# Rotary-embedding instruction order and semaphores on the Vector engine, and the set-up of the running-minimum column before the score reduction

A Trainium2 kernel in raw Bass, reviewed for correctness before it was run.

## The reference

~~~python
import jax, jax.numpy as jnp
from jax import lax
import numpy as np
D_MODEL = 1024
BATCH = 1
SEQ = 512
DEPTH = 2
N_MIXERS = 2
HEAD_DIM = 64
N_HEADS = D_MODEL // HEAD_DIM
DILATED_GROUPS = ((128, 1), (512, 4), (2048, 16))
N_GROUPS = len(DILATED_GROUPS)
ROPE_THETA = 500000.0
ROPE_DIM = HEAD_DIM // 4
BLK = 64
CONV_WIDTH = 3
FFN_HIDDEN = -(-8 * D_MODEL // (3 * 256)) * 256
NORM_EPS = 1e-6
NEG_INF = -1e30
kernel_name = "hybrid_dilated_attn_shortconv_adaln_encoder"
def rms_norm(x, g):
    xf = x.astype(jnp.float32)
    r = lax.rsqrt(jnp.mean(xf * xf, axis=-1, keepdims=True) + NORM_EPS)
    return (xf * r).astype(x.dtype) * g
def modulate(h, shift, scale):
    return h * (1 + scale) + shift
def rope_partial(x, pos):
    half = ROPE_DIM // 2
    inv = ROPE_THETA ** (-jnp.arange(half, dtype=jnp.float32) * (2.0 / ROPE_DIM))
    ang = pos.astype(jnp.float32)[:, None] * inv[None, :]
    cos = jnp.cos(ang)[None, :, None, :]
    sin = jnp.sin(ang)[None, :, None, :]
    xr = x[..., :ROPE_DIM].astype(jnp.float32)
    x1, x2 = xr[..., :half], xr[..., half:]
    rot = jnp.concatenate([x1 * cos - x2 * sin, x2 * cos + x1 * sin], axis=-1).astype(x.dtype)
    return jnp.concatenate([rot, x[..., ROPE_DIM:]], axis=-1)
def banded_window_attention(q, k, v, half_window):
    N, L, H, Dh = q.shape
    nb = -(-L // BLK)
    Lp = nb * BLK
    qb = jnp.pad(q, ((0, 0), (0, Lp - L), (0, 0), (0, 0))).reshape(N, nb, BLK, H, Dh)
    def neighbourhood(t):
        t = jnp.pad(t, ((0, 0), (BLK, Lp - L + BLK), (0, 0), (0, 0))).reshape(N, nb + 2, BLK, H, Dh)
        return jnp.concatenate([t[:, :-2], t[:, 1:-1], t[:, 2:]], axis=2)
    kb, vb = neighbourhood(k), neighbourhood(v)
    qpos = jnp.arange(nb)[:, None] * BLK + jnp.arange(BLK)[None, :]
    kpos = jnp.arange(nb)[:, None] * BLK - BLK + jnp.arange(3 * BLK)[None, :]
    kp = kpos[:, None, :]
    mask = (jnp.abs(qpos[:, :, None] - kp) <= half_window) & (kp >= 0) & (kp < L)
    s = jnp.einsum('nbqhd,nbkhd->nbhqk', qb, kb, preferred_element_type=jnp.float32) * (Dh ** -0.5)
    s = jnp.where(mask[None, :, None], s, NEG_INF)
    m = jnp.max(s, axis=-1, keepdims=True)
    p = jnp.exp(s - m)
    l = jnp.sum(p, axis=-1, keepdims=True)
    o = jnp.einsum('nbhqk,nbkhd->nbqhd', p.astype(v.dtype), vb, preferred_element_type=jnp.float32)
    o = o / jnp.transpose(l, (0, 1, 3, 2, 4))
    lse = jnp.transpose((m + jnp.log(l))[..., 0], (0, 1, 3, 2))
    o = o.reshape(N, Lp, H, Dh)[:, :L]
    lse = lse.reshape(N, Lp, H)[:, :L]
    return o, lse
def dilated_attention(q, k, v, dilation, half_window):
    B, S, H, Dh = q.shape
    L = S // dilation
    def split(t):
        return t.reshape(B, L, dilation, H, Dh).transpose(0, 2, 1, 3, 4).reshape(B * dilation, L, H, Dh)
    o, lse = banded_window_attention(split(q), split(k), split(v), half_window)
    o = o.reshape(B, dilation, L, H, Dh).transpose(0, 2, 1, 3, 4).reshape(B, S, H, Dh)
    lse = lse.reshape(B, dilation, L, H).transpose(0, 2, 1, 3).reshape(B, S, H)
    return o, lse
def dilated_mixture_mixer(h, w_qkv, w_o, pos):
    B, S, _ = h.shape
    qkv = (h @ w_qkv).reshape(B, S, N_GROUPS, 3, N_HEADS, HEAD_DIM)
    outs, lses = [], []
    for g, (window, dil) in enumerate(DILATED_GROUPS):
        q = rope_partial(qkv[:, :, g, 0], pos)
        k = rope_partial(qkv[:, :, g, 1], pos)
        o, lse = dilated_attention(q, k, qkv[:, :, g, 2], dil, window // (2 * dil))
        outs.append(o)
        lses.append(lse)
    wts = jax.nn.softmax(jnp.stack(lses, axis=0), axis=0)
    o = jnp.einsum('gbsh,gbshd->bshd', wts, jnp.stack(outs, axis=0))
    return o.reshape(B, S, D_MODEL).astype(h.dtype) @ w_o
def short_conv_mixer(h, w_in, conv_w, w_out):
    b_gate, c_gate, u = jnp.split(h @ w_in, 3, axis=-1)
    z = lax.conv_general_dilated(
        c_gate * u, conv_w[:, None, :], window_strides=(1,),
        padding=[((CONV_WIDTH - 1) // 2, (CONV_WIDTH - 1) // 2)],
        dimension_numbers=('NWC', 'WIO', 'NWC'), feature_group_count=D_MODEL)
    return (b_gate * z) @ w_out
def swiglu_ffn(h, w_in, w_out):
    g, u = jnp.split(h @ w_in, 2, axis=-1)
    return (jax.nn.silu(g) * u) @ w_out
def setup_inputs(seed: int = 0) -> dict:
    key = jax.random.key(seed)
    ks = jax.random.split(key, 16)
    D, F = D_MODEL, FFN_HIDDEN
    n_a = (DEPTH + N_MIXERS - 1) // N_MIXERS
    n_b = DEPTH // N_MIXERS
    nrm = lambda k, shape, fan: jax.random.normal(k, shape, jnp.float32) * (fan ** -0.5)
    return {
        "x": jax.random.normal(ks[0], (BATCH, SEQ, D), jnp.float32),
        "c": jax.random.normal(ks[1], (BATCH, D), jnp.float32),
        "attn_w_qkv": nrm(ks[2], (n_a, D, N_GROUPS * 3 * D), D),
        "attn_w_o": nrm(ks[3], (n_a, D, D), D),
        "conv_w_in": nrm(ks[4], (n_b, D, 3 * D), D),
        "conv_w": nrm(ks[5], (n_b, CONV_WIDTH, D), CONV_WIDTH),
        "conv_w_out": nrm(ks[6], (n_b, D, D), D),
        "ada_w": nrm(ks[7], (DEPTH, D, 6 * D), D),
        "ada_b": 0.02 * jax.random.normal(ks[8], (DEPTH, 6 * D), jnp.float32),
        "norm_mix_g": 1.0 + 0.02 * jax.random.normal(ks[9], (DEPTH, D), jnp.float32),
        "norm_ffn_g": 1.0 + 0.02 * jax.random.normal(ks[10], (DEPTH, D), jnp.float32),
        "ffn_w_in": nrm(ks[11], (DEPTH, D, 2 * F), D),
        "ffn_w_out": nrm(ks[12], (DEPTH, F, D), F),
        "final_g": 1.0 + 0.02 * jax.random.normal(ks[13], (D,), jnp.float32),
    }
def reference(x, c, attn_w_qkv, attn_w_o, conv_w_in, conv_w, conv_w_out, ada_w, ada_b,
              norm_mix_g, norm_ffn_g, ffn_w_in, ffn_w_out, final_g):
    pos = jnp.arange(x.shape[1], dtype=jnp.int32)
    cond = jax.nn.silu(c)
    for i in range(DEPTH):
        mod = (cond @ ada_w[i] + ada_b[i])[:, None, :]
        sh1, sc1, g1, sh2, sc2, g2 = jnp.split(mod, 6, axis=-1)
        h = modulate(rms_norm(x, norm_mix_g[i]), sh1, sc1)
        j = i // N_MIXERS
        if i % N_MIXERS == 0:
            y = dilated_mixture_mixer(h, attn_w_qkv[j], attn_w_o[j], pos)
        else:
            y = short_conv_mixer(h, conv_w_in[j], conv_w[j], conv_w_out[j])
        x = x + g1 * y
        h = modulate(rms_norm(x, norm_ffn_g[i]), sh2, sc2)
        x = x + g2 * swiglu_ffn(h, ffn_w_in[i], ffn_w_out[i])
    return rms_norm(x, final_g)
_drawn_inputs = setup_inputs
def setup_inputs(seed=0):
    import zlib
    import numpy as np
    out = dict(_drawn_inputs(seed))
    spreads = {}
    factors = {'norm_ffn_g': 2.885, 'norm_mix_g': 3.16, 'final_g': 2.779}
    for name, (base, spread) in spreads.items():
        noise = np.random.default_rng([zlib.crc32(name.encode()), seed]).standard_normal(out[name].shape)
        drawn = base * np.exp(spread * noise) if base else spread * noise
        out[name] = __import__('jax').numpy.asarray(drawn.astype(out[name].dtype))
    for name, factor in factors.items():
        out[name] = (out[name] * factor).astype(out[name].dtype)
    return out
~~~

## The kernel before

This version passed the check below.

Parts that the change does not touch are left out, as marked.

~~~python
from contextlib import ExitStack
import numpy as np
import concourse.bass as bass
from concourse import mybir
F32 = mybir.dt.float32
F32R = mybir.dt.float32r
ALU = mybir.AluOpType
ACT = mybir.ActivationFunctionType
AX_X = mybir.AxisListType.X
P = 128
D = 1024
S = 512
KT = D // P
F = 2816
FT = F // P
FH = FT // 2
DH = 64
GROUPS = 3
CLS = 4
EPS = 1e-6
SCALE = DH ** -0.5
NEG = -1e30
WIN = DH
WSTART = (0, 16, 48, 64)
HEAD_PAIRS = 4
BLOCKS = 8
SLAB = BLOCKS * P
RING = 3
HALF_SLABS = 36
WO0 = 2 * HALF_SLABS
FFN0 = WO0 + KT
FFN_SLABS = 2 * (2 * FH + FH)
CONV_IN = FFN0 + FFN_SLABS
CONV_OUT = CONV_IN + 3 * KT
FFN1 = CONV_OUT + KT
SLABS = FFN1 + FFN_SLABS
AJ = 512
ARING = 4
JOBS_START = 4
JOBS_L0 = 12
JOBS = 24
CHUNKS_PAIR = ((0, 1), (2,), (3,), (4, 5), (6,), (7,))
CHUNKS_FFN = tuple(tuple(divmod(c, 8) for c in range(a, b)) for a, b in ((0, 6), (6, 11), (11, 16)))
LINKS_PAIR = 29
FFO_BANK = (0, 1, 2, 3, 4, 5, 4, 5)
HID_O, HID_F0, HID_CONV, HID_F1 = 0, KT, KT + 2 * FH, 2 * KT + 2 * FH
SH1, SC1, G1, SH2, SC2, G2 = (KT * n for n in range(6))
L1 = 6 * KT
def encoder(nc, xT, cT, wstream, adaw, adab, gains, convw, masks, rope, ident, outT):
    with ExitStack() as ctx:
        start = nc.sbuf_base
        at = [(start + 63) // 64 * 64]
        def sb(name, shape, dt=F32):
            t = nc.alloc_sbuf_tensor_at(name, shape, dt, offset=at[0])
            at[0] += (4 * int(np.prod(shape[1:])) + 63) // 64 * 64
            return t
        def sem(name):
            return ctx.enter_context(nc.semaphore(name))
        x = sb("x", [P, KT, S])
        hh = sb("h_hi", [P, KT, S], F32R)
        hl = sb("h_lo", [P, KT, S], F32R)
        raw = sb("w_raw", [P, RING, SLAB])
        whi = sb("w_hi", [P, RING, SLAB], F32R)
        wlo = sb("w_lo", [P, RING, SLAB], F32R)
        aring = sb("ada_ring", [P, ARING, AJ])
        acc = sb("ada_acc", [P, AJ])
        modv = sb("mod", [P, 12 * KT])
        bias = sb("ada_bias", [P, 12 * KT])
        cond = sb("cond", [P, KT])
        gain = sb("gains", [P, 5 * KT])
        aff = sb("mod_gain", [P, 4 * KT])
        cw = sb("conv_w", [P, 3 * KT])
        ones = sb("ones", [P, P])
        idn = sb("ident", [P, P])
        rstd = sb("rstd", [P, S])
        region = at[0]
        cosT = sb("cos", [P, S])
        sinT = sb("sin", [P, S])
        mask = sb("mask", [P, CLS, S + 2 * P])
        V = sb("v", [P, GROUPS, CLS, S])
        q0 = {(a, b): sb(f"q0_{a}{b}", [P, S], F32R) for a in ("hi", "lo") for b in (0, 1)}
        k0h = sb("k0_hi", [P, S], F32R)
        k0l = sb("k0_lo", [P, S], F32R)
        qg = {(g, b): sb(f"q{g}_{b}", [P, S]) for g in (1, 2) for b in (0, 1)}
        kg = {g: sb(f"k{g}", [P, S]) for g in (1, 2)}
        ropeA = sb("rope_a", [P, S])
        ropeB = sb("rope_b", [P, S])
        Sb = sb("probs", [P, 4, S + 2 * P])
        nmax = sb("neg_max", [P, 4])
        den = sb("denom", [P, 4])
        rden = sb("denom_inv", [P, 4])
        PT0 = sb("probs_t0", [P, CLS, CLS, WIN])
        PT12 = sb("probs_t12", [P, 2, CLS, P])
        oraw = sb("o", [P, KT, S])
        assert at[0] <= nc.sbuf_usable_end, at[0]
        at[0] = region
        hidh = sb("hid_hi", [P, FH, S], F32R)
        hidl = sb("hid_lo", [P, FH, S], F32R)
        gate = sb("gate", [P, 3, S])
        cbuf = sb("conv_c", [P, S])
        cu = sb("conv_cu", [P, S + 2])
        zb = sb("conv_z", [P, S])
        sq = sb("squares", [P, KT, S])
        ssum = sb("square_sum", [P, S])
        xr = sb("x_rstd", [P, 2, S])
        hraw = sb("h_raw", [P, 2, S])
        assert at[0] <= nc.sbuf_usable_end, at[0]
        ps = ctx.enter_context(nc.psum_tensor("ps", [P, 8, 512], F32))
        flat = ps[:, :, :].rearrange("p b n -> p (b n)")
        MODB = 7
        SBANK, PTB, OB = 2, 4, 6
        raw_in = [sem(f"raw_in{i}") for i in range(RING)]
        hi_ready = sem("hi_ready")
        lo_ready = sem("lo_ready")
        slab_done = sem("slab_done")
        ada_in = [sem(f"ada_in{i}") for i in range(ARING)]
        ada_acc = sem("ada_acc")
        ada_red = sem("ada_red")
        small_in = sem("small_in")
        tables_in = sem("tables_in")
        x_in = sem("x_in")
        cond_ready = sem("cond_ready")
        setup = sem("setup")
        sq_ready = sem("sq_ready")
        ssum_ready = sem("ssum_ready")
        ssq_ready = sem("ssq_ready")
        var_ready = sem("var_ready")
        rstd_ready = sem("rstd_ready")
        xr_ready = sem("xr_ready")
        hraw_ready = sem("hraw_ready")
        hhi_ready = sem("hhi_ready")
        h_ready = sem("h_ready")
        v_done = sem("v_done")
        v_act = sem("v_act")
        v_dve = sem("v_dve")
        rope_raw = sem("rope_raw")
        rope_read = sem("rope_read")
        q0_hi = sem("q0_hi")
        qk_ready = sem("qk_ready")
        s_done = sem("s_done")
        s_read = sem("s_read")
        exp_done = sem("exp_done")
        prob_ready = sem("prob_ready")
        pt_done = sem("pt_done")
        pt0_ready = sem("pt0_ready")
        pt12_ready = sem("pt12_ready")
        pv_done = sem("pv_done")
        o_ready = sem("o_ready")
        x_upd = sem("x_upd")
        ffo_done = sem("ffo_done")
        gate_ready = sem("gate_ready")
        hid_hi = sem("hid_hi_ready")
        hid_lo = sem("hid_lo_ready")
        cpy_ready = sem("cpy_ready")
        y_raw = sem("y_raw")
        link_dve = sem("link_dve")
        link_act = sem("link_act")
        fin_ready = sem("fin_ready")
        out_done = sem("out_done")
        def wblk(t, slot, b, n=P):
            return t[:, slot, b * P:b * P + n]
        def classes(ap):
            return ap.rearrange("p (m r) -> p r m", r=CLS)
        U_WO, U_F0, U_CO = KT, 3 * KT, 4 * KT
        block = ctx.enter_context(nc.Block())
        @block.sync
        def _(sp):
            def load_slab(q, c):
                n = 3 * q + c
                if not (isinstance(n, int) and n < RING):
                    sp.wait_ge(lo_ready, n - 2)
                sp.dma_start(raw[:, c % RING, :], wstream[n]).then_inc(raw_in[c % RING], 16)
            def load_ada(job, k):
                if not (isinstance(job, int) and job == 0 and k < ARING):
                    sp.wait_ge(ada_acc, 8 * job + k - 3)
                sp.dma_start(aring[:, k % ARING, :], adaw[job, k]).then_inc(ada_in[k % ARING], 16)
            sp.dma_start(cond[:, :], cT).then_inc(small_in, 16)
            sp.dma_start(bias[:, :], adab).then_inc(small_in, 16)
            sp.dma_start(gain[:, :], gains).then_inc(small_in, 16)
            for k in range(ARING):
                load_ada(0, k)
            sp.dma_start(x[:, :, :], xT).then_inc(x_in, 16)
            for n in range(RING):
                load_slab(0, n)
            for k in range(ARING, 8):
                load_ada(0, k)
            with sp.Fori(1, JOBS_START) as job:
                for k in range(8):
                    load_ada(job, k)
            sp.dma_start(cw[:, :], convw).then_inc(tables_in, 16)
            sp.dma_start(idn[:, :], ident).then_inc(tables_in, 16)
            sp.dma_start(cosT[:, :], rope[0]).then_inc(tables_in, 16)
            sp.dma_start(sinT[:, :], rope[1]).then_inc(tables_in, 16)
            sp.dma_start(mask[:, :, :], masks).then_inc(tables_in, 16)
            with sp.Fori(0, 2) as hf:
                with sp.Fori(0, 4) as i:
                    for c in range(3):
                        load_slab(hf * 12 + i + 1, c)
                with sp.Fori(0, 4) as pr:
                    for c in range(6):
                        for k in CHUNKS_PAIR[c]:
                            load_ada(JOBS_START + hf * 4 + pr, k)
                        load_slab(hf * 12 + pr * 2 + 5, c)
            for m in range(KT):
                load_slab(WO0 // 3 + 1, m)
            for half in range(2):
                n0 = FFN0 + half * 3 * FH + RING
                with sp.Fori(0, 3) as i:
                    for t in range(3):
                        for jj, k in CHUNKS_FFN[t]:
                            load_ada(JOBS_L0 + half * 6 + i * 2 + jj, k)
                        for s in range(2):
# ... lines 213 to 243 left out
        def _(act):
            def high(q, c):
                n = 3 * q + c
                if isinstance(n, int):
                    if n >= SLABS:
                        return
                    if n >= RING:
                        act.wait_ge(slab_done, n - 2)
                else:
                    act.wait_ge(slab_done, n - 2)
                act.wait_ge(raw_in[c % RING], (q + c // RING) * 16 + 16)
# ... lines 255 to 282 left out
            with act.Fori(0, 2) as hf:
                for g in range(GROUPS):
                    for s in range(4):
                        high(hf * 12, 4 * g + s + 2)
                    for tt in (0, 1):
                        act.wait_ge(v_done, hf * 9 + 3 * g + tt + 1)
                        nc.scalar.copy(V[:, g, tt, :], ps[:, tt, :]).then_inc(v_act, 1)
                for pr in range(4):
                    for i in range(6):
# ... lines 292 to 294 left out
                        if i == 0:
                            for b in (0, 1):
                                r = slice(DH * b, DH * b + DH)
                                nc.scalar.copy(q0["hi", b][r, :].rearrange("p (r m) -> p r m", r=CLS),
                                               classes(ropeA[r, :])).then_inc(q0_hi, 1)
                        if i == 1:
                            nc.scalar.copy(k0h[:, :], ropeA[:, :]).then_inc(q0_hi, 1)
                    for u in range(10):
                        if u < 8:
                            n = hf * 32 + (8 * pr + u)
                            act.wait_ge(s_read, n + 1)
                            nc.scalar.activation(Sb[:, u % 4, :], Sb[:, u % 4, :], ACT.Exp,
                                                 bias=nmax[:, u % 4:u % 4 + 1], scale=-1.0,
                                                 accum_out=den[:, u % 4:u % 4 + 1]).then_inc(exp_done, 1)
                        if u >= 2:
# ... lines 310 to 319 left out
                    nc.scalar.copy(oraw[:, bass.ds(hf * 4 + pr, 1), :].rearrange("p a (m r) -> p (a r) m", r=CLS),
                                   ps[:, OB, :].rearrange("p (r m) -> p r m", r=CLS)).then_inc(o_ready, 1)
            for t in range(KT):
                act.wait_ge(o_ready, t + 1)
# ... lines 324 to 326 left out
            def ffn(i, base, upd):
                norm_in(i, upd)
                norm_out(i, SH2 if i == 1 else L1 + SH2)
                for half in range(2):
                    n0 = base + half * 3 * FH
                    def gated(slabs, t):
                        act.wait_ge(slab_done, slabs)
                        nc.scalar.activation(gate[:, t % 3, :], ps[:, 2 * (t % 3), :],
                                             ACT.Silu).then_inc(gate_ready, 1)
                    with act.Fori(0, 3) as it:
# ... lines 337 to 349 left out
            with act.Fori(0, KT // 2) as it:
                for t in range(2):
# ... lines 352 to 354 left out
                    act.wait_ge(y_raw, it * 2 + t)
                    nc.scalar.copy(cbuf[:, :], ps[:, 3 * t + 1, :]).then_inc(cpy_ready, 1)
            for m in range(KT):
                high(0, CONV_OUT + m + 2)
# ... lines 359 to 362 left out
        def _(dve):
            step = {"base": 0, "n": 0}
            def link(ins):
                step["n"] += 1
                ins.then_inc(link_dve, 1)
# ... lines 368 to 374 left out
            def ada_chunk(job, k):
                dve.wait_ge(ada_in[k % ARING], job * 32 + 16 * (k // ARING) + 16)
                src = aring[:, k % ARING, :]
                if k == 0:
                    dve.wait_ge(ada_red, job)
                    nc.vector.tensor_scalar(acc[:, :], src, cond[:, 0:1], None, ALU.mult).then_inc(ada_acc, 1)
                else:
                    dve.wait_ge(ada_acc, job * 8 + k)
                    nc.vector.scalar_tensor_tensor(out=acc[:, :], in0=src, scalar=cond[:, k:k + 1], in1=acc[:, :],
                                                   op0=ALU.mult, op1=ALU.add).then_inc(ada_acc, 1)
            def mod_add(job, jobs):
                dve.wait_ge(ada_red, job + jobs)
                c = bass.ds(job * 4, 4 * jobs)
                link(nc.vector.tensor_tensor(modv[:, c], ps[:, MODB, c], bias[:, c], ALU.add))
            def norm(i, vec):
                for t in range(KT):
                    dve.wait_ge(sq_ready, i * KT + t + 1)
                    if t == 0:
                        link(nc.vector.tensor_copy(ssum[:, :], sq[:, 0, :]))
                    elif t < KT - 1:
                        link(nc.vector.tensor_tensor(ssum[:, :], ssum[:, :], sq[:, t, :], ALU.add))
                    else:
                        nc.vector.tensor_tensor(ssum[:, :], ssum[:, :], sq[:, t, :],
                                                ALU.add).then_inc(ssum_ready, 1)
                if vec is not None:
                    a = slice(KT * i, KT * i + KT)
                    sc = slice(vec, vec + KT)
                    link(nc.vector.scalar_tensor_tensor(out=aff[:, a], in0=modv[:, sc], scalar=1.0,
                                                        in1=gain[:, KT * i:KT * i + KT],
                                                        op0=ALU.add, op1=ALU.mult))
                dve.wait_ge(ssq_ready, i + 1)
                link(nc.vector.tensor_scalar(ssum[:, :], ps[:, 0, :], 1.0 / D, EPS, ALU.mult, ALU.add))
                nc.vector.reciprocal(ssum[:, :], ssum[:, :]).then_inc(var_ready, 1)
                dve.wait_ge(rstd_ready, i + 1)
                for t in range(KT):
                    if vec is None:
                        if t == 0:
                            dve.wait_ge(ssum_ready, i + 1)
                        nc.vector.scalar_tensor_tensor(out=sq[:, t, :], in0=x[:, t, :],
                                                       scalar=gain[:, KT * i + t:KT * i + t + 1],
                                                       in1=rstd[:, :], op0=ALU.mult,
                                                       op1=ALU.mult).then_inc(fin_ready, 1)
                        continue
                    if i * KT + t >= 2:
                        dve.wait_ge(hraw_ready, i * KT + t - 1)
                    nc.vector.tensor_tensor(xr[:, t % 2, :], x[:, t, :], rstd[:, :], ALU.mult).then_inc(xr_ready, 1)
                    if t:
                        low_h(i, t - 1)
                if vec is not None:
                    low_h(i, KT - 1)
            def low_h(i, t):
                dve.wait_ge(hhi_ready, i * KT + t + 1)
                nc.vector.tensor_tensor(hl[:, t, :], hraw[:, t % 2, :], hh[:, t, :].bitcast(F32),
                                        ALU.subtract).then_inc(h_ready, 1)
            nc.vector.memset(ones[:, :], 1.0).then_inc(setup, 1)
            dve.wait_ge(cond_ready, 1)
            with dve.Fori(0, JOBS_START) as job:
                for k in range(8):
                    ada_chunk(job, k)
            mod_add(0, JOBS_START)
            norm(0, SC1)
            for b in (0, 1):
                r = slice(DH * (1 - b), DH * (1 - b) + DH)
                for t in (q0["hi", b], q0["lo", b], qg[1, b], qg[2, b]):
                    nc.vector.memset(t[r, :].bitcast(F32) if t in (q0["hi", b], q0["lo", b]) else t[r, :],
                                     0.0).then_inc(setup, 1)
            swap = [(j + 8) % 16 if j < 16 else j for j in range(32)]
            with dve.Fori(0, 2) as hf:
                enter(hf, HEAD_PAIRS * LINKS_PAIR)
                for g in range(GROUPS):
                    for tt in (2, 3):
                        if tt == 2:
                            dve.wait_ge(v_done, hf * 9 + 3 * g + 3)
                        else:
                            dve.wait_ge(slab_done, hf * HALF_SLABS + 4 * g + 4)
                        nc.vector.tensor_copy(V[:, g, tt, :], ps[:, tt, :]).then_inc(v_dve, 1)
                for pr in range(4):
                    job = hf * 4 + (JOBS_START + pr)
                    for i in range(6):
                        for k in CHUNKS_PAIR[i]:
                            ada_chunk(job, k)
                        g, is_k = i // 2, i % 2
                        dve.wait_ge(slab_done, hf * HALF_SLABS + (12 + 6 * pr + i + 1))
                        if pr == 0 and i == 0:
                            dve.wait_ge(tables_in, 80)
                        if i == 1 or i == 2:
                            dve.wait_ge(q0_hi, hf * 12 + (3 * pr + (2 if i == 1 else 3)))
                        link(nc.vector.stream_shuffle(ropeB[:, :], ps[:, i % 2, :], swap))
                        nc.vector.tensor_tensor(ropeA[:, :], ps[:, i % 2, :], cosT[:, :],
                                                ALU.mult).then_inc(rope_read, 1)
                        link(nc.vector.tensor_tensor(ropeB[:, :], ropeB[:, :], sinT[:, :], ALU.mult))
                        dve.wait_ge(rope_read, hf * 24 + (6 * pr + i + 1))
                        if g == 0:
                            nc.vector.tensor_tensor(ropeA[:, :], ropeA[:, :], ropeB[:, :],
                                                    ALU.add).then_inc(rope_raw, 1)
                            if is_k:
                                dve.wait_ge(q0_hi, hf * 12 + (3 * pr + 3))
                                link(nc.vector.tensor_tensor(k0l[:, :], ropeA[:, :], k0h[:, :].bitcast(F32),
                                                             ALU.subtract))
                            else:
                                for b in (0, 1):
                                    r = slice(DH * b, DH * b + DH)
                                    dve.wait_ge(q0_hi, hf * 12 + (3 * pr + b + 1))
                                    link(nc.vector.tensor_tensor(
                                        q0["lo", b][r, :].rearrange("p (r m) -> p r m", r=CLS),
                                        classes(ropeA[r, :]),
                                        q0["hi", b][r, :].bitcast(F32).rearrange("p (r m) -> p r m", r=CLS),
                                        ALU.subtract))
                        elif is_k:
                            ins = nc.vector.tensor_tensor(kg[g][:, :].rearrange("p (r m) -> p r m", r=CLS),
                                                          classes(ropeA[:, :]), classes(ropeB[:, :]), ALU.add)
                            if g == 2:
                                ins.then_inc(qk_ready, 1)
                            else:
                                link(ins)
                        else:
                            for b in (0, 1):
                                r = slice(DH * b, DH * b + DH)
                                link(nc.vector.tensor_tensor(
                                    qg[g, b][r, :].rearrange("p (r m) -> p r m", r=CLS),
                                    classes(ropeA[r, :]), classes(ropeB[r, :]), ALU.add))
                    for u in range(10):
                        if u < 8:
                            n = hf * 32 + (8 * pr + u)
                            dve.wait_ge(s_done, n + 1)
                            if u >= 4 or pr:
                                dve.wait_ge(pt_done, n - 3)
                            nc.vector.tensor_tensor_reduce(
                                Sb[:, u % 4, :], flat[:, SBANK * 512:SBANK * 512 + 768], mask[:, u % 4, :],
                                -SCALE, 3e38, ALU.add, ALU.min, nmax[:, u % 4:u % 4 + 1]).then_inc(s_read, 1)
                        if 1 <= u < 9:
                            w = u - 1
                            dve.wait_ge(exp_done, hf * 32 + (8 * pr + w + 1))
                            link(nc.vector.reciprocal(rden[:, w % 4:w % 4 + 1], den[:, w % 4:w % 4 + 1]))
                            nc.vector.tensor_scalar(Sb[:, w % 4, :], Sb[:, w % 4, :], rden[:, w % 4:w % 4 + 1],
                                                    None, ALU.mult).then_inc(prob_ready, 1)
                        if u >= 2:
                            w = u - 2
                            dve.wait_ge(pt_done, hf * 32 + (8 * pr + w + 1))
                            if w in (0, 4):
                                dve.wait_ge(pv_done, hf * 8 + (2 * pr + w // 4))
                            nc.vector.tensor_copy(PT12[:, :, w % 4, :],
                                                  ps[:, PTB + 1, 0:256].rearrange("p (g n) -> p g n", g=2)
                                                  ).then_inc(pt12_ready, 1)
                    mod_add(job, 1)
                leave(2)
            for t in range(KT):
                dve.wait_ge(hid_hi, t + 1)
                nc.vector.tensor_tensor(hl[:, t, :], oraw[:, t, :], hh[:, t, :].bitcast(F32),
                                        ALU.subtract).then_inc(hid_lo, 1)
            def residual(src, gvec, m):
                nc.vector.scalar_tensor_tensor(out=x[:, m, :], in0=src, scalar=modv[:, gvec + m:gvec + m + 1],
                                               in1=x[:, m, :], op0=ALU.mult, op1=ALU.add).then_inc(x_upd, 1)
            for m in range(KT):
                dve.wait_ge(slab_done, WO0 + m + 1)
                residual(ps[:, m % 2, :], G1, m)
            def ffn(i, base, layer, upd):
                norm(i, layer * L1 + SC2)
                for half in range(2):
                    n0 = base + half * 3 * FH
                    g0 = (HID_F1 if layer else HID_F0) + half * FH
                    gates = (2 * layer + half) * FH
                    def hidden(slabs, cnt, t, dst):
                        dve.wait_ge(slab_done, slabs)
                        dve.wait_ge(gate_ready, dst + (gates + 1))
                        gt = gate[:, t % 3, :]
                        link(nc.vector.tensor_tensor(gt, gt, ps[:, 2 * (t % 3) + 1, :], ALU.mult))
                        hi = hidh[:, bass.ds(dst, 1), :].rearrange("p a n -> p (a n)")
                        lo = hidl[:, bass.ds(dst, 1), :].rearrange("p a n -> p (a n)")
                        nc.vector.tensor_copy(hi, gt).then_inc(hid_hi, 1)
                        dve.wait_ge(hid_hi, cnt + 1)
                        nc.vector.tensor_tensor(lo, gt, hi.bitcast(F32), ALU.subtract).then_inc(hid_lo, 1)
                    with dve.Fori(0, 3) as it:
                        enter(it, 3 + (layer == 0))
                        job = it * 2 + (JOBS_L0 + half * 6)
                        for t in range(3):
                            if layer == 0:
                                for jj, k in CHUNKS_FFN[t]:
                                    ada_chunk(job + jj, k)
                            hidden(it * 6 + (n0 + 2 * t + 2), it * 3 + (g0 + t), t, it * 3 + t)
                        if layer == 0:
                            mod_add(job, 2)
                        leave(3)
                    for t in range(9, FH):
                        hidden(n0 + 2 * t + 2, g0 + t, t, t)
                    for m in range(KT):
                        if m < KT - 1:
                            dve.wait_ge(ffo_done, (2 * layer + half) * (KT - 1) + m + 1)
                        else:
                            dve.wait_ge(slab_done, n0 + 3 * FH)
                        if half:
                            dve.wait_ge(x_upd, upd + m + 1)
                        residual(ps[:, FFO_BANK[m], :], layer * L1 + G2, m)
            ffn(1, FFN0, 0, U_WO)
            norm(2, L1 + SC1)
            link(nc.vector.memset(cu[:, :], 0.0))
            with dve.Fori(0, KT // 2) as it:
                enter(it, 2 * 4)
                for t in range(2):
                    m = it * 2 + t
                    dve.wait_ge(slab_done, it * 6 + (CONV_IN + 3 * t + 3))
                    dve.wait_ge(cpy_ready, m + 1)
                    link(nc.vector.tensor_tensor(cu[:, 1:S + 1], cbuf[:, :], ps[:, 3 * t + 2, :], ALU.mult))
                    link(nc.vector.tensor_scalar(zb[:, :], cu[:, 0:S], cw[:, bass.ds(m * 3, 1)], None, ALU.mult))
                    for w in (1, 2):
                        link(nc.vector.scalar_tensor_tensor(out=zb[:, :], in0=cu[:, w:S + w],
                                                            scalar=cw[:, bass.ds(m * 3 + w, 1)], in1=zb[:, :],
                                                            op0=ALU.mult, op1=ALU.add))
                    nc.vector.tensor_tensor(zb[:, :], zb[:, :], ps[:, 3 * t, :], ALU.mult).then_inc(y_raw, 1)
                    dve.wait_ge(y_raw, m + 1)
                    hi = hidh[:, bass.ds(m, 1), :].rearrange("p a n -> p (a n)")
# ... lines 586 to 590 left out
            for m in range(KT):
                dve.wait_ge(slab_done, CONV_OUT + m + 1)
                residual(ps[:, m % 2, :], L1 + G1, m)
            ffn(3, FFN1, 1, U_CO)
            norm(4, None)
        @block.tensor
        def _(pe):
# ... lines 598 to 604 left out
            def project(q, c, bank, ah=hh, al=hl, tiles=None):
                s = slab(q, c)
                for k in range(KT):
                    if tiles is not None:
                        pe.wait_ge(tiles[0], tiles[1] + k + 1)
                    last = passes(ps[:, bank, :], wblk(whi, s, k), wblk(wlo, s, k), ah[:, k, :], al[:, k, :],
                                  k == 0, k == KT - 1)
                last.then_inc(slab_done, 1)
            def reduce_ada(job):
                pe.wait_ge(ada_acc, job * 8 + 8)
                for c in range(AJ // P):
                    last = nc.tensor.matmul(ps[:, MODB, bass.ds(job * 4 + c, 1)], acc[:, c * P:c * P + P],
                                            ones[:, 0:1], start=True, stop=True)
                last.then_inc(ada_red, 1)
            def mean_square(i):
                pe.wait_ge(ssum_ready, i + 1)
                nc.tensor.matmul(ps[:, 0, :], ones[:, :], ssum[:, :], start=True, stop=True).then_inc(ssq_ready, 1)
            def values(hf, pr, head):
                units = hf * 32 + (8 * pr + 4 * head + 4)
# ... lines 624 to 629 left out
                for g in (1, 2):
                    for r in range(CLS):
                        nc.tensor.matmul(ps[rows, OB, r * P:r * P + P], V[:, g, r, cols], PT12[:, g - 1, r, :],
                                         start=(g == 1 and r == 0), stop=False)
                out = ps[rows, OB, :].rearrange("p (r m) -> p r m", r=CLS)
                for t in range(CLS):
                    last = nc.tensor.matmul(out[:, :, WSTART[t]:WSTART[t] + WIN], V[:, 0, t, cols], PT0[:, t, :, :],
# ... lines 637 to 645 left out
            with pe.Fori(0, 2) as hf:
                for g in range(GROUPS):
                    for s in range(4):
                        sl = slab(hf * 12, 4 * g + s)
                        for tt in range(CLS):
                            if s == 0 and g:
                                if tt < 2:
                                    pe.wait_ge(v_act, hf * 6 + 2 * (g - 1) + tt + 1)
                                else:
                                    pe.wait_ge(v_dve, hf * 6 + 2 * (g - 1) + tt - 1)
                            for kk in range(2):
                                k = 2 * s + kk
                                tok = slice(tt * P, tt * P + P) if g == 0 else slice(tt, S, CLS)
                                wh = whi[:, sl, kk * 512:kk * 512 + 512]
                                wl = wlo[:, sl, kk * 512:kk * 512 + 512]
                                out = ps[:, tt, :]
                                nc.tensor.matmul(out, hh[:, k, tok], wh, start=(k == 0), stop=False)
                                nc.tensor.matmul(out, hh[:, k, tok], wl, start=False, stop=False)
# ... lines 664 to 667 left out
                for pr in range(4):
                    for i in range(6):
                        if i >= 2:
                            pe.wait_ge(rope_read, hf * 24 + (6 * pr + i - 1))
                        elif pr == 0:
                            if i == 0:
                                pe.wait_ge(v_act, hf * 6 + 6)
                        project(hf * 12, 12 + 6 * pr + i, i % 2)
                    for u in range(10):
                        if u < 8:
                            head, r = u // 4, u % 4
                            n = hf * 32 + (8 * pr + u)
                            if u == 0:
                                pe.wait_ge(qk_ready, hf * 4 + (pr + 1))
                                if pr == 0:
                                    pe.wait_ge(v_dve, hf * 6 + 6)
                            if u or pr:
                                pe.wait_ge(s_read, n)
                            rs = slice(r * P, r * P + P)
                            out = ps[:, SBANK, :]
                            nc.tensor.matmul(out, q0["hi", head][:, rs], k0h[:, :], start=True, stop=False)
                            nc.tensor.matmul(out, q0["lo", head][:, rs], k0h[:, :], start=False, stop=False)
                            nc.tensor.matmul(out, q0["hi", head][:, rs], k0l[:, :], start=False, stop=True)
                            for g in (1, 2):
                                last = nc.tensor.matmul(ps[:, SBANK + 1, (g - 1) * P:g * P], qg[g, head][:, rs],
                                                        kg[g][:, rs], start=True, stop=True)
                            last.then_inc(s_done, 1)
                        if u == 1:
                            reduce_ada(hf * 4 + (JOBS_START + pr))
# ... lines 697 to 709 left out
            for m in range(KT):
                if m >= 2:
                    pe.wait_ge(x_upd, m - 1)
                project(WO0 // 3, m, m % 2, tiles=(hid_lo, HID_O) if m == 0 else None)
            def ffn(i, base, layer, upd):
                mean_square(i)
                for half in range(2):
                    n0 = base + half * 3 * FH
                    g0 = (HID_F1 if layer else HID_F0) + half * FH
                    def pair(q, c, t, cnt, ready):
                        pe.wait_ge(hid_lo, cnt)
                        for s in range(2):
                            project(q, c + s, 2 * (t % 3) + s, tiles=ready if s == 0 else None)
                    if half == 1:
                        pe.wait_ge(x_upd, upd + KT)
                    with pe.Fori(0, 3) as it:
                        for t in range(3):
                            pair(it * 2 + n0 // 3, n0 % 3 + 2 * t, t, it * 3 + (g0 + t - 2),
                                 (h_ready, KT * i) if half == 0 and t == 0 else None)
                            if layer == 0 and t:
                                reduce_ada(it * 2 + (JOBS_L0 + half * 6 + t - 1))
                    for t in range(9, FH):
                        pair(0, n0 + 2 * t, t, g0 + t - 2, None)
                    for b in range(FH * KT):
# ... lines 734 to 739 left out
                        if k == 0 and m >= 6:
                            pe.wait_ge(x_upd, upd + KT * half + m - 1)
                        last = passes(ps[:, FFO_BANK[m], :], wblk(whi, s, b % BLOCKS), wblk(wlo, s, b % BLOCKS),
                                      hidh[:, k, :], hidl[:, k, :], k == 0, k == FH - 1)
                        if k == FH - 1 and m < KT - 1:
# ... lines 745 to 749 left out
            with pe.Fori(0, KT // 2) as it:
                for t in range(2):
                    pe.wait_ge(hid_lo, it * 2 + (HID_CONV + t - 1))
                    for s in range(3):
                        project(it * 2 + CONV_IN // 3, CONV_IN % 3 + 3 * t + s, 3 * t + s,
                                tiles=(h_ready, 2 * KT) if s == 0 and t == 0 else None)
            for m in range(KT):
                if m == 0:
                    pe.wait_ge(hid_lo, HID_CONV + KT - 1)
                if m >= 2:
                    pe.wait_ge(x_upd, U_F0 + m - 1)
                project(0, CONV_OUT + m, m % 2, hidh, hidl, tiles=(hid_lo, HID_CONV) if m == 0 else None)
            ffn(3, FFN1, 1, U_CO)
            mean_square(4)
# ... lines 764 to 813 left out
def kernel(x, c, attn_w_qkv, attn_w_o, conv_w_in, conv_w, conv_w_out, ada_w, ada_b, norm_mix_g, norm_ffn_g,
# ... lines 815 to 836 left out
    args = [nc.dram_tensor(k, v.shape, mybir.dt.from_np(v.dtype), kind="ExternalInput").ap() for k, v in arrays.items()]
    args.append(nc.dram_tensor("outT", (P, KT, S), F32, kind="ExternalOutput").ap())
# ... lines 839 to 842 left out
~~~

## The change

The change shortens the `link` chain in the rotary step. The cosine product is issued first and the shuffle straight behind it, so two independent reads of the projection's PSUM bank run back to back. The shuffle, now the last reader, releases the bank through `rope_read`, and a new semaphore `link_cos` guards the later read of `ropeA`; `LINKS_PAIR` falls to match. In the attention loop the waits are reordered, and the `nmax` column is set to zero before each masked min-reduction fills it.

~~~diff
--- before.py
+++ after.py
@@ -40,9 +40,9 @@
 JOBS_L0 = 12
 JOBS = 24
 CHUNKS_PAIR = ((0, 1), (2,), (3,), (4, 5), (6,), (7,))
 CHUNKS_FFN = tuple(tuple(divmod(c, 8) for c in range(a, b)) for a, b in ((0, 6), (6, 11), (11, 16)))
-LINKS_PAIR = 29
+LINKS_PAIR = 23
 FFO_BANK = (0, 1, 2, 3, 4, 5, 4, 5)
 HID_O, HID_F0, HID_CONV, HID_F1 = 0, KT, KT + 2 * FH, 2 * KT + 2 * FH
 SH1, SC1, G1, SH2, SC2, G2 = (KT * n for n in range(6))
 L1 = 6 * KT
@@ -153,9 +153,9 @@
         hid_lo = sem("hid_lo_ready")
         cpy_ready = sem("cpy_ready")
         y_raw = sem("y_raw")
         link_dve = sem("link_dve")
-        link_act = sem("link_act")
+        link_cos = sem("link_cos")
         fin_ready = sem("fin_ready")
         out_done = sem("out_done")
         def wblk(t, slot, b, n=P):
             return t[:, slot, b * P:b * P + n]
@@ -454,17 +454,18 @@
                         for k in CHUNKS_PAIR[i]:
                             ada_chunk(job, k)
                         g, is_k = i // 2, i % 2
                         dve.wait_ge(slab_done, hf * HALF_SLABS + (12 + 6 * pr + i + 1))
+                        if i == 1 or i == 2:
+                            dve.wait_ge(q0_hi, hf * 12 + (3 * pr + (2 if i == 1 else 3)))
                         if pr == 0 and i == 0:
                             dve.wait_ge(tables_in, 80)
-                        if i == 1 or i == 2:
-                            dve.wait_ge(q0_hi, hf * 12 + (3 * pr + (2 if i == 1 else 3)))
-                        link(nc.vector.stream_shuffle(ropeB[:, :], ps[:, i % 2, :], swap))
                         nc.vector.tensor_tensor(ropeA[:, :], ps[:, i % 2, :], cosT[:, :],
-                                                ALU.mult).then_inc(rope_read, 1)
+                                                ALU.mult).then_inc(link_cos, 1)
+                        nc.vector.stream_shuffle(ropeB[:, :], ps[:, i % 2, :], swap).then_inc(rope_read, 1)
+                        dve.wait_ge(rope_read, hf * 24 + (6 * pr + i + 1))
                         link(nc.vector.tensor_tensor(ropeB[:, :], ropeB[:, :], sinT[:, :], ALU.mult))
-                        dve.wait_ge(rope_read, hf * 24 + (6 * pr + i + 1))
+                        dve.wait_ge(link_cos, hf * 24 + (6 * pr + i + 1))
                         if g == 0:
                             nc.vector.tensor_tensor(ropeA[:, :], ropeA[:, :], ropeB[:, :],
                                                     ALU.add).then_inc(rope_raw, 1)
                             if is_k:
@@ -495,11 +496,12 @@
                                     classes(ropeA[r, :]), classes(ropeB[r, :]), ALU.add))
                     for u in range(10):
                         if u < 8:
                             n = hf * 32 + (8 * pr + u)
-                            dve.wait_ge(s_done, n + 1)
                             if u >= 4 or pr:
                                 dve.wait_ge(pt_done, n - 3)
+                            dve.wait_ge(s_done, n + 1)
+                            nc.vector.memset(nmax[:, u % 4:u % 4 + 1], 0.0)
                             nc.vector.tensor_tensor_reduce(
                                 Sb[:, u % 4, :], flat[:, SBANK * 512:SBANK * 512 + 768], mask[:, u % 4, :],
                                 -SCALE, 3e38, ALU.add, ALU.min, nmax[:, u % 4:u % 4 + 1]).then_inc(s_read, 1)
                         if 1 <= u < 9:
~~~

## The check

The check is the build for the chip, then a run in the instruction-level simulator with its race detector on. The run must end, and the outputs must be finite and agree with the reference within bounds. The ways it can end:

A. it passes
B. a data race: two accesses to the same memory (SBUF, PSUM or DRAM) that nothing orders, a PSUM bank conflict among them
C. a semaphore race: a wait that different increments can meet, or an increment or clear that is not ordered with a wait and can change what the wait sees
D. deadlock or hang: instructions wait on each other for ever, whether the build finds the cycle, the simulator stops, or the run times out
E. NaN or inf turns up in an output or on the way
F. wrong values: finite, but they differ from the reference by more than the check allows
G. a read of memory that was never written or still holds another tile's data, or an access out of bounds
H. the build refuses the kernel: no space, an operand or instruction that the hardware rules do not allow, or a check of the builder such as low-precision accumulation
I. the chip stops the program with an error

## The review, before the run

**Link counts.** Per head pair the old code made 12 links for shuffle and sine. It made 8 more for q/k outputs (2+1, 2+1, 2+0), 8 for reciprocals and 1 in `mod_add`, which gives 29. The six shuffles no longer call `link`, so 23 is right, and `enter(hf, HEAD_PAIRS * LINKS_PAIR)` steps by 92.

**`link_cos` and `rope_read` counts.** Each rises once per `i`: 6 per pair, 24 per `hf`, 48 in all. The waits use `hf * 24 + (6 * pr + i + 1)`, which fits. Each DVE wait comes before the next increment, so no other increment can meet it. The PE's `rope_read` waits for `i >= 2` keep their values.

**`ropeB`.** The shuffle writes it, the `rope_read` wait follows, and the sine product then updates it under `link`. The read-after-write is closed.

**`ropeA`.** The `link_cos` wait stands before the add and before the class-ordered reads. The `q0_hi` wait now precedes the cosine product, so ScalarE has finished copying the old `ropeA`. Safe.

**PSUM banks 0 and 1.** Both readers follow the `slab_done` wait. The PE overwrites bank `i % 2` two tiles later, after the shuffle's `rope_read`. The cosine read's own increment goes to `link_cos`, which the PE never waits on, so only VectorE's in-order completion covers it. The old code had a link wait between the two readers, so this ordering is new. The passing version already relied on in-order completion elsewhere: many matmuls are released by one `last.then_inc(slab_done, 1)`, and two `v_dve` copies are told apart by count. Probably accepted, but not certain. Across pairs, `qk_ready` follows the `link_cos` wait, so that case is fully ordered.

**Deadlock.** Swapping the `pt_done` and `s_done` waits changes nothing, since both were already required before the reduction. `pt_done >= n - 3` concerns unit n-4, and its producers do not depend on unit n's reduction.

**`nmax` against ScalarE.** The memset of column `u % 4` comes after DVE has waited `exp_done` for unit n-4, through the `w = u - 1` branch three steps earlier. At pair boundaries the `u = 8` step has waited for unit 7. ScalarE's old bias read is therefore finished.

**`nmax` against the reduction.** This is the weak point. `nc.vector.memset(nmax[:, u % 4:u % 4 + 1], 0.0)` has no `then_inc`, and nothing waits on it. The next instruction, `tensor_tensor_reduce`, writes the same `[P,1]` column as its accumulator output. Both are VectorE instructions on the same bytes, and only program order separates them.

Elsewhere the visible VectorE code puts a semaphore between dependent instructions. Examples are `link(nc.vector.memset(cu[:, :], 0.0))`, the `link` chain on `zb`, and a `ssum_ready` wait before `sq` is reused. The Trainium skill's VectorE page says the DRAIN between DVE instructions does not make a same-engine read-after-write safe. A detector that wants a semaphore for any same-engine conflict will report this pair at its first execution (`hf = 0`, `pr = 0`, `u = 0`). One that takes in-order writes as ordered will let it pass.

**Values.** The reduction starts from 3e38 and overwrites the column, so the zero is not needed. Even if it were folded in, the shift would be `min(0, -max)`, and softmax does not depend on the shift. The cosine, sine and shuffle arithmetic is unchanged.

**Build.** The shape and dtype of the memset are ordinary. `link_act` disappears, and no use of it is visible. A use in the omitted lines would stop the build, but the replacement suggests it was dead.

**Least trust.** The bare memset followed by the reduction on `nmax` comes first, and the cosine read released only through the shuffle's `rope_read` second. If the first is reported, the repair is to give the memset a counted semaphore wait or to drop it, since the reduction does not need it.

Chances: A 0.41, B 0.49, C 0.03, D 0.02, E 0.01, F 0.01, G 0.01, H 0.02, I 0.00.

Forecast: B

## The result

The version failed with a data race.

~~~text
RaceCondition: Single-core race (core 0)
WRITE(neg_max_85) without proper synchronization with prior op WRITE(neg_max_85) which is DVE instruction #113, but this WRITE is only synchronized with DVE instructions through #112.
Prior Instruction I-2763 : DVE Memset wait:S[s_done]>=R[DVE_tmp_2760] out=[dt.float32@neg_max_85_set:[[4, 128], [1, 1]]] mode=Const constant=0 
Current Instruction I-2764 : DVE TENSOR_TENSOR_REDUCE_ADD_MIN out=[dt.float32@probs_84_set:[[3072, 128], [1, 768]], dt.float32@neg_max_85_set:[[4, 128], [1, 1]]] in=[dt.float32@ps_set+1024:[[4096, 128], [1, 768]], dt.float32@mask_68_set:[[3072, 128], [1, 768]], 300000000000000000000000000000000000000, -0.125] isa_opcode=174 verify=True op_name=TENSOR_TENSOR_REDUCE_ADD_MIN rd1_en=True subdim=0 shape=CustomDveShape.TTSS imm2=0.0 row=1 perf_max=0 stateful=False 
~~~

## The repair

A later version passed the same check. Against the failing version:

~~~diff
--- before.py
+++ after.py
@@ -81,18 +81,19 @@
         q0 = {(a, b): sb(f"q0_{a}{b}", [P, S], F32R) for a in ("hi", "lo") for b in (0, 1)}
         k0h = sb("k0_hi", [P, S], F32R)
         k0l = sb("k0_lo", [P, S], F32R)
         qg = {(g, b): sb(f"q{g}_{b}", [P, S]) for g in (1, 2) for b in (0, 1)}
         kg = {g: sb(f"k{g}", [P, S]) for g in (1, 2)}
         ropeA = sb("rope_a", [P, S])
         ropeB = sb("rope_b", [P, S])
         Sb = sb("probs", [P, 4, S + 2 * P])
         nmax = sb("neg_max", [P, 4])
+        turn = sb("turn", [P, 4])
         den = sb("denom", [P, 4])
         rden = sb("denom_inv", [P, 4])
         PT0 = sb("probs_t0", [P, CLS, CLS, WIN])
         PT12 = sb("probs_t12", [P, 2, CLS, P])
         oraw = sb("o", [P, KT, S])
         assert at[0] <= nc.sbuf_usable_end, at[0]
         at[0] = region
         hidh = sb("hid_hi", [P, FH, S], F32R)
         hidl = sb("hid_lo", [P, FH, S], F32R)
@@ -494,19 +495,19 @@
                                 link(nc.vector.tensor_tensor(
                                     qg[g, b][r, :].rearrange("p (r m) -> p r m", r=CLS),
                                     classes(ropeA[r, :]), classes(ropeB[r, :]), ALU.add))
                     for u in range(10):
                         if u < 8:
                             n = hf * 32 + (8 * pr + u)
                             if u >= 4 or pr:
                                 dve.wait_ge(pt_done, n - 3)
                             dve.wait_ge(s_done, n + 1)
-                            nc.vector.memset(nmax[:, u % 4:u % 4 + 1], 0.0)
+                            nc.vector.memset(turn[:, u % 4:u % 4 + 1], 0.0)
                             nc.vector.tensor_tensor_reduce(
                                 Sb[:, u % 4, :], flat[:, SBANK * 512:SBANK * 512 + 768], mask[:, u % 4, :],
                                 -SCALE, 3e38, ALU.add, ALU.min, nmax[:, u % 4:u % 4 + 1]).then_inc(s_read, 1)
                         if 1 <= u < 9:
                             w = u - 1
                             dve.wait_ge(exp_done, hf * 32 + (8 * pr + w + 1))
                             link(nc.vector.reciprocal(rden[:, w % 4:w % 4 + 1], den[:, w % 4:w % 4 + 1]))
                             nc.vector.tensor_scalar(Sb[:, w % 4, :], Sb[:, w % 4, :], rden[:, w % 4:w % 4 + 1],
                                                     None, ALU.mult).then_inc(prob_ready, 1)
~~~

## Which parts matter

Each of these was run through the same check:

- only the part of the repair at lines 90 to 90 (from `den = sb("denom", [P, 4])`) of the failing version: failed with a data race, as before

## Why

The fault is one added line, `nc.vector.memset(nmax[:, u % 4:u % 4 + 1], 0.0)`. It has no `then_inc`, and nothing waits for it. The next VectorE instruction, `tensor_tensor_reduce`, gives `nmax[:, u % 4:u % 4 + 1]` as its accumulator output. Both write the same `[P, 1]` column, with only program order between them.

The message names exactly this pair. The prior instruction is `DVE Memset`, writing `neg_max_85` and carrying the wait on `s_done`. The current one is `TENSOR_TENSOR_REDUCE_ADD_MIN`, writing `neg_max_85` with the same pattern and showing no wait.

The numbers can be counted out, taking `ones` as #1 and assuming that `enter`, whose lines are omitted, issues no counted instruction.

- The `ones` memset is 1.
- The start-up `ada_chunk` loop adds 4 × 8 = 32, giving 33, and `mod_add` gives 34.
- `norm(0, SC1)` adds 8 sums, 1 for `aff`, 2 for the variance, 8 for `xr` and 8 for `low_h`. That gives 61.
- The zeroing memsets for `q0` and `qg` add 8 (69), and the `V` copies add 6 (75).
- In pair 0, `ada_chunk` adds 8 (83), and cosine, shuffle and sine add 3 × 6 (101).
- The rotary outputs add 3 + 2 + 2 + 1 + 2 + 1 = 11, giving 112.

So #112 is the `kg[2]` add that increments `qk_ready`, and #113 is the memset at `hf = 0`, `pr = 0`, `u = 0`. This also explains "only synchronized with DVE instructions through #112". The PE waits `qk_ready` at `u == 0`, then increments `s_done`, and DVE waits `s_done` before the memset. That round trip vouches for everything up to #112. The memset comes after the wait, so nothing vouches for it.

The repair moves the memset to a new buffer, `nc.vector.memset(turn[:, u % 4:u % 4 + 1], 0.0)`. After that `nmax` has one writer per unit, the reduction, whose `s_read` orders it for ScalarE. The conflict itself is removed, so this is a cure and not a silencing. The declaration `turn = sb("turn", [P, 4])` is needed only so that the redirected memset has a target. The run with that declaration alone failed with the same kind of race, so the redirected memset is what cures it.

The repaired memset feeds nothing in the code shown. The reduction does not need a zeroed column: the version before the change had no such memset, and the later version no longer writes zero to `nmax`. Both passed. Deleting the memset should therefore also pass (not run). So should giving it a counted semaphore wait before the reduction (not run).

The rotary reorder, `link_cos`, `LINKS_PAIR = 23` and the swapped waits have nothing to do with the fault. The repair leaves them all unchanged and the later version passed. That includes the cosine read of the PSUM bank, released to the PE within a head pair only through the shuffle's `rope_read`.

The evidence does not settle why an instruction without a reader stays between the `s_done` wait and the reduction.

## On a chip

Probably no visible harm: the reduction must stream 768 columns before its minimum is complete, so the one-element zero should land first, and even a surviving zero would only change the softmax shift, which cancels unless the exponential overflows or every term of a row underflows. This is an argument from the code. The Trainium skill's VectorE page measures unsafe same-engine read-after-write without a semaphore but gives no measurement for two writes, so nothing shown decides it.

## The review in hindsight

The review was right in letter, line and trip. The deciding step was that the memset "has no `then_inc`, and nothing waits on it", followed by the remark that the next instruction writes the same column and "only program order separates them". It also placed the first report at `hf = 0`, `pr = 0`, `u = 0`, which the instruction count confirms.

It left the detector's rule open and gave A 0.41. Its skill citation concerns a read after a write, whereas this pair is two writes. One of its own examples was the closer precedent: `link(nc.vector.memset(cu[:, :], 0.0))` guards a VectorE memset whose bytes the later `cu[:, 1:S + 1]` product writes again on the same engine. The same `link` also covers the later reads of the two edge columns, and its wait lies in omitted lines, so it does not isolate the rule for two writes. Singling it out would still have supported a somewhat firmer forecast.

Its second suspicion, the cosine read released through the shuffle's `rope_read`, is closed by the later passing version, which keeps that code unchanged.

## What to carry to other kernels

When an initialising write is added in front of an instruction that writes the same bytes, treat the two as a conflict even when both are on VectorE: this race detector asks for a wait or an explicit drain between them. A wait placed before the first of the two orders neither against the other, so check which instruction each wait vouches for. Check too whether the initial value is needed at all, since here the reduction passed both before and after without it.
